# Rescheduling of the conformer convolution front end and its last channel tile, with a moved diagonal buffer, earlier early-weight splits and a split final store

A Trainium2 kernel in raw Bass, reviewed for correctness before it was run.

## The reference

~~~python
import jax, jax.numpy as jnp
from jax import lax
import numpy as np
D_MODEL = 1024
BATCH = 1
SEQ = 512
DEPTH = 2
N_MIXERS = 2
CONV_CH = D_MODEL
CONV_KERNEL = 31
GMLP_CHUNK = 128
GMLP_GROUPS = 8
GMLP_DFF = 2 * D_MODEL
GMLP_HALF = GMLP_DFF // 2
GMLP_GROUP_CH = GMLP_HALF // GMLP_GROUPS
FFN_HIDDEN = 2816
FFN_CONV = 3
DEEPNORM_ALPHA = (2.0 * DEPTH) ** 0.25
DEEPNORM_BETA = (8.0 * DEPTH) ** -0.25
LN_EPS = 1e-5
N_CONV_LAYERS = (DEPTH + 1) // 2
N_GMLP_LAYERS = DEPTH // 2
kernel_name = "hybrid_conformer_gmlp_deepnorm"
def layer_norm(x, g, b):
    xf = x.astype(jnp.float32)
    mu = jnp.mean(xf, axis=-1, keepdims=True)
    xc = xf - mu
    var = jnp.mean(xc * xc, axis=-1, keepdims=True)
    y = xc * lax.rsqrt(var + LN_EPS)
    return (y * g.astype(jnp.float32) + b.astype(jnp.float32)).astype(x.dtype)
def causal_depthwise_conv(x, w, b):
    k, c = w.shape
    y = lax.conv_general_dilated(
        x, w[:, None, :].astype(x.dtype), window_strides=(1,), padding=[(k - 1, 0)],
        dimension_numbers=("NWC", "WIO", "NWC"), feature_group_count=c)
    return y + b
def conformer_conv_module(x, w_in, b_in, w_dw, b_dw, ln_g, ln_b, w_out, b_out):
    h = x @ w_in + b_in
    a, gate = jnp.split(h, 2, axis=-1)
    h = a * jax.nn.sigmoid(gate)
    h = causal_depthwise_conv(h, w_dw, b_dw)
    h = jax.nn.silu(layer_norm(h, ln_g, ln_b))
    return h @ w_out + b_out
def chunked_spatial_gating(x, w_in, b_in, ln_g, ln_b, w_s, b_s, w_out, b_out):
    bsz, t, _ = x.shape
    z = jax.nn.gelu(x @ w_in + b_in, approximate=False)
    u, v = jnp.split(z, 2, axis=-1)
    v = layer_norm(v, ln_g, ln_b)
    n_chunks = t // GMLP_CHUNK
    v = v.reshape(bsz, n_chunks, GMLP_CHUNK, GMLP_GROUPS, GMLP_GROUP_CH)
    mask = jnp.tril(jnp.ones((GMLP_CHUNK, GMLP_CHUNK), dtype=bool))
    w_causal = jnp.where(mask[None], w_s, jnp.zeros((), w_s.dtype))
    s = jnp.einsum("gts,bnsgc->bntgc", w_causal, v) + b_s.T[:, :, None]
    s = s.reshape(bsz, t, GMLP_HALF)
    return (u * s) @ w_out + b_out
def conv_ffn(x, w_up, b_up, w_dw, b_dw, w_down, b_down):
    h = x @ w_up + b_up
    h = causal_depthwise_conv(h, w_dw, b_dw)
    g, val = jnp.split(h, 2, axis=-1)
    return (jax.nn.silu(g) * val) @ w_down + b_down
def setup_inputs(seed: int = 0) -> dict:
    key = jax.random.key(seed)
    ks = iter(jax.random.split(key, 32))
    def nrm(shape, std):
        return jax.random.normal(next(ks), shape, jnp.float32) * std
    def xavier_out(shape):
        fan_in, fan_out = shape[-2], shape[-1]
        return nrm(shape, DEEPNORM_BETA * (2.0 / (fan_in + fan_out)) ** 0.5)
    na, nb, d = N_CONV_LAYERS, N_GMLP_LAYERS, D_MODEL
    inp = {}
    inp["x"] = nrm((BATCH, SEQ, d), 1.0)
    inp["conv_w_in"] = nrm((na, d, 2 * CONV_CH), d ** -0.5)
    inp["conv_b_in"] = nrm((na, 2 * CONV_CH), 0.02)
    inp["conv_w_dw"] = nrm((na, CONV_KERNEL, CONV_CH), CONV_KERNEL ** -0.5)
    inp["conv_b_dw"] = nrm((na, CONV_CH), 0.02)
    inp["conv_ln_g"] = 1.0 + nrm((na, CONV_CH), 0.05)
    inp["conv_ln_b"] = nrm((na, CONV_CH), 0.02)
    inp["conv_w_out"] = xavier_out((na, CONV_CH, d))
    inp["conv_b_out"] = nrm((na, d), 0.02)
    inp["gmlp_w_in"] = nrm((nb, d, GMLP_DFF), d ** -0.5)
    inp["gmlp_b_in"] = nrm((nb, GMLP_DFF), 0.02)
    inp["gmlp_ln_g"] = 1.0 + nrm((nb, GMLP_HALF), 0.05)
    inp["gmlp_ln_b"] = nrm((nb, GMLP_HALF), 0.02)
    inp["gmlp_w_s"] = nrm((nb, GMLP_GROUPS, GMLP_CHUNK, GMLP_CHUNK), 0.5 * GMLP_CHUNK ** -0.5)
    inp["gmlp_b_s"] = 1.0 + nrm((nb, GMLP_GROUPS, GMLP_CHUNK), 0.1)
    inp["gmlp_w_out"] = xavier_out((nb, GMLP_HALF, d))
    inp["gmlp_b_out"] = nrm((nb, d), 0.02)
    inp["ffn_w_up"] = nrm((DEPTH, d, 2 * FFN_HIDDEN), d ** -0.5)
    inp["ffn_b_up"] = nrm((DEPTH, 2 * FFN_HIDDEN), 0.02)
    inp["ffn_w_dw"] = nrm((DEPTH, FFN_CONV, 2 * FFN_HIDDEN), FFN_CONV ** -0.5)
    inp["ffn_b_dw"] = nrm((DEPTH, 2 * FFN_HIDDEN), 0.02)
    inp["ffn_w_down"] = xavier_out((DEPTH, FFN_HIDDEN, d))
    inp["ffn_b_down"] = nrm((DEPTH, d), 0.02)
    inp["norm1_g"] = 1.0 + nrm((DEPTH, d), 0.05)
    inp["norm1_b"] = nrm((DEPTH, d), 0.02)
    inp["norm2_g"] = 1.0 + nrm((DEPTH, d), 0.05)
    inp["norm2_b"] = nrm((DEPTH, d), 0.02)
    return inp
def reference(x, conv_w_in, conv_b_in, conv_w_dw, conv_b_dw, conv_ln_g, conv_ln_b,
              conv_w_out, conv_b_out, gmlp_w_in, gmlp_b_in, gmlp_ln_g, gmlp_ln_b,
              gmlp_w_s, gmlp_b_s, gmlp_w_out, gmlp_b_out, ffn_w_up, ffn_b_up,
              ffn_w_dw, ffn_b_dw, ffn_w_down, ffn_b_down, norm1_g, norm1_b,
              norm2_g, norm2_b):
    for i in range(DEPTH):
        j = i // N_MIXERS
        if i % N_MIXERS == 0:
            y = conformer_conv_module(x, conv_w_in[j], conv_b_in[j], conv_w_dw[j], conv_b_dw[j],
                                      conv_ln_g[j], conv_ln_b[j], conv_w_out[j], conv_b_out[j])
        else:
            y = chunked_spatial_gating(x, gmlp_w_in[j], gmlp_b_in[j], gmlp_ln_g[j], gmlp_ln_b[j],
                                       gmlp_w_s[j], gmlp_b_s[j], gmlp_w_out[j], gmlp_b_out[j])
        x = layer_norm(DEEPNORM_ALPHA * x + y, norm1_g[i], norm1_b[i])
        y = conv_ffn(x, ffn_w_up[i], ffn_b_up[i], ffn_w_dw[i], ffn_b_dw[i],
                     ffn_w_down[i], ffn_b_down[i])
        x = layer_norm(DEEPNORM_ALPHA * x + y, norm2_g[i], norm2_b[i])
    return x
_drawn_inputs = setup_inputs
def setup_inputs(seed=0):
    import zlib
    import numpy as np
    out = dict(_drawn_inputs(seed))
    spreads = {}
    factors = {'conv_b_in': 8.0,
     'conv_b_dw': 6.127,
     'conv_ln_g': 4.127,
     'conv_ln_b': 8.0,
     'conv_b_out': 4.019,
     'gmlp_b_in': 8.0,
     'gmlp_ln_g': 8.0,
     'gmlp_ln_b': 42.643,
     'gmlp_b_out': 4.05,
     'ffn_b_up': 5.427,
     'ffn_b_dw': 5.555,
     'ffn_b_down': 2.798,
     'gmlp_b_s': 2.877}
    for name, (base, spread) in spreads.items():
        noise = np.random.default_rng([zlib.crc32(name.encode()), seed]).standard_normal(out[name].shape)
        drawn = base * np.exp(spread * noise) if base else spread * noise
        out[name] = __import__('jax').numpy.asarray(drawn.astype(out[name].dtype))
    for name, factor in factors.items():
        out[name] = (out[name] * factor).astype(out[name].dtype)
    return out
~~~

## The kernel before

This version passed the check below.

Parts that the change does not touch are left out, as marked.

~~~python
import concourse.bass as bass
from concourse import mybir
P = 128
D = 1024
SEQ = 512
DEPTH = 2
NT = SEQ // P
KD = D // P
HID = 2816
KH = HID // P
HALF = 512
TAPS = 31
PAD = TAPS - 1
FTAPS = 3
FPAD = FTAPS - 1
GROUPS = 8
ALPHA = (2.0 * DEPTH) ** 0.25
EPS = 1e-5
UNIT = 1024
U_CONV_IN = 0
U_CONV_OUT = U_CONV_IN + 2 * KD
U_UP0 = U_CONV_OUT + KD
U_DOWN0 = U_UP0 + 2 * KH
U_GV = U_DOWN0 + KH
U_GU = U_GV + KD
U_GOUT = U_GU + KD
U_UP1 = U_GOUT + KD
U_DOWN1 = U_UP1 + 2 * KH
UNITS = U_DOWN1 + KH
RAW = 4
RING = 4
LEAD = 3
LAST = 4
EARLY = (U_UP0, U_GV, U_UP1)
BEFORE_EARLY = (U_UP0 - 1, U_UP1 - 1)
IS_EARLY = [u in BEFORE_EARLY or any(e <= u < e + RING for e in EARLY) for u in range(UNITS)]
IN_RING = [u for u in range(UNITS) if not IS_EARLY[u]]
PE_TAPS = [11] * (KD - 1) + [17]
DV_TAPS = [TAPS - n for n in PE_TAPS]
C_CIN_B = 0
C_CDW_W = C_CIN_B + 2 * KD
C_CDW_B = C_CDW_W + KD * TAPS
C_CLN_G = C_CDW_B + KD
C_CLN_B = C_CLN_G + KD
C_GU_B = C_CLN_B + KD
C_FUP_B = C_GU_B + KD
C_FDW_W = C_FUP_B + DEPTH * KH * 2
C_FDW_B = C_FDW_W + DEPTH * KH * 2 * FTAPS
NPAR = C_FDW_B + DEPTH * KH * 2
(R_N1G, R_N1B, R_N2G, R_N2B, R_N3G, R_N3B, R_N4G, R_N4B, R_BO1, R_BO2, R_BO3, R_BO4,
 R_GVB, R_GLG, R_GLB, R_GBS, NROW) = range(17)
def build_trunk(nc, x_tm_d, x_fm_d, weights_d, params_d, rows_d, spatial_d, out_d):
    f32 = mybir.dt.float32
    f32r = mybir.dt.float32r
    ALU = mybir.AluOpType
    ACT = mybir.ActivationFunctionType
    base = (nc.sbuf_base + 63) // 64 * 64
    at = [base]
    def place(name, shape, dt, offset=None):
        size = 4
        for n in shape[1:]:
# ... lines 62 to 99 left out
    at[0] = h0
    CW = PAD + SEQ
    xraw = place("xraw", [P, KD, SEQ], f32)
    glu = place("glu", [P, 2, CW], f32)
    gluh = place("gluh", [P, 2, CW], f32r)
    glul = place("glul", [P, 2, CW], f32r)
    sig = place("sig", [P, SEQ], f32)
    a0 = at[0]
    acc = place("acc", [P, 2, SEQ], f32)
    dwh = place("dwh", [P, KD * TAPS], f32r, a0)
    cbuf = place("cbuf", [P, 2, SEQ], f32)
    dwl = place("dwl", [P, KD * TAPS], f32)
    diagh = [place(f"diagh{b}", [P, PE_TAPS[KD - 2 + b], P], f32r) for b in range(2)]
    diagl = [place(f"diagl{b}", [P, PE_TAPS[KD - 2 + b], P], f32r) for b in range(2)]
    ctm = place("ctm", [P, NT, D], f32)
    slb = place("slb", [P, 2, SEQ], f32)
    assert at[0] <= hend
    eh = place("eh", [P, RING, UNIT], f32r, h0 + 4096)
    el = place("el", [P, RING, UNIT], f32r, h0 + 49152)
    bh = place("bh", [P, UNIT], f32r, h0 + 36864)
    bl = place("bl", [P, UNIT], f32r, h0 + 36864 + 4096)
    scaled = place("scaled", [P, D], f32, h0)
    squares = place("squares", [P, D], f32, h0 + 20480)
    wsraw = place("wsraw", [P, GROUPS, P], f32, h0)
    vh = place("vh", [P, NT, D], f32r, h0 + 4096)
# ... lines 125 to 132 left out
    ps = nc.alloc_psum_tensor("ps", [P, 8, 512], f32)
# ... lines 134 to 180 left out
    PAD_TAPS = 2 * 2 * FTAPS
# ... lines 182 to 201 left out
    XC = X0 + KD
    XN = [XC + 2 * NT * (n + 1) for n in range(3)]
    B0 = [0, 0, 4, 4]
    B1 = [4, 4, 0, 0]
    def split_at(u):
        if u in BEFORE_EARLY:
            return bh[:, :], bl[:, :]
# ... lines 209 to 213 left out
    def wait_split(eng, u):
# ... lines 215 to 218 left out
        elif u == U_GV:
            eng.wait_ge(w_used, U_GV - LAST)
        elif u == U_UP1:
            eng.wait_ge(sp, GROUPS)
        elif not IS_EARLY[u] and IN_RING.index(u) >= RING:
            eng.wait_ge(w_used, IN_RING[IN_RING.index(u) - RING] + 1)
    block = nc.Block()
    block.__enter__()
    @block.sync
    def _(eng):
        def load(slot, unit):
            eng.dma_start(raw[:, slot, :], weights_d[bass.ds(unit, 1), :, :].rearrange("o p n -> p (o n)")
                          ).then_inc(raw_in[slot], 16)
        load(0, 0)
        for k in range(KD):
            eng.dma_start(xraw[:, k, :], x_fm_d[:, k, :]).then_inc(xfm_in[k], 16)
        load(1, 1)
        eng.dma_start(par[:, :], params_d).then_inc(par_in, 16)
        load(2, 2)
        load(3, 3)
        for u in range(RAW, 2 * RAW):
            eng.wait_ge(w_lo, u - RAW + 1)
            load(u - RAW, u)
            t = u - RAW
            eng.dma_start(res[:, t, :], x_tm_d[t * P:(t + 1) * P, :]).then_inc(xtm_in, 16)
        eng.dma_start(brow[:, :], rows_d[R_BO1:R_BO1 + 1, :].partition_broadcast(P)).then_inc(bo_in, 16)
        eng.dma_start(grow[:, :], rows_d[R_N1G:R_N1G + 1, :].partition_broadcast(P)).then_inc(norm_in, 16)
        eng.dma_start(brow_n[:, :], rows_d[R_N1B:R_N1B + 1, :].partition_broadcast(P)).then_inc(norm_in, 16)
        with eng.Fori(2, UNITS // RAW) as i:
            for s in range(RAW):
                eng.wait_ge(w_lo, i * RAW + (s - RAW + 1))
                load(s, i * RAW + s)
        for t in range(NT):
            eng.wait_ge(x_ok, 3 * NT + t + 1)
            eng.dma_start(out_d[t * P:(t + 1) * P, :], res[:, t, :]).then_inc(out_done, 16)
        eng.wait_ge(out_done, 16 * NT)
    @block.gpsimd
    def _(eng):
        def root(k, t, n):
            eng.wait_ge(eps_ok, k + 1)
            eng.tensor_tensor(rstd[:, t:t + n], veps[:, t:t + n], half_m[:, t:t + n], ALU.pow).then_inc(rstd_ok, 1)
        def mixer_root(k, seen, t, n):
            eng.wait_ge(var_ok, seen)
            eng.tensor_scalar(veps[:, t:t + n], mv[:, t:t + n, 1], EPS, None, ALU.add).then_inc(eps_ok, 1)
            root(k, t, n)
        def norm_root(k, seen, t):
            eng.wait_ge(sq_ok, seen)
            eng.tensor_scalar(veps[:, t:t + 1], sqs[:, t:t + 1], 1.0 / D, EPS, ALU.mult, ALU.add).then_inc(eps_ok, 1)
            root(k, t, 1)
        eng.memset(half_m[:, :], -0.5).then_inc(const_ok, 1)
# ... lines 269 to 274 left out
        for t in range(NT):
            eng.tensor_scalar(res[:, t, :], res[:, t, :], ALPHA, None, ALU.mult).then_inc(res_mul, 1)
            eng.wait_ge(res_mul, t + 1)
            eng.tensor_tensor(res[:, t, :], res[:, t, :], brow[:, :], ALU.add).then_inc(res0_ok, 1)
        mixer_root(0, 1, 0, NT)
        for n in range(2):
# ... lines 281 to 291 left out
    def _(eng):
        def his(units):
            for u in units:
                if u < UNITS:
                    wait_split(eng, u)
                    eng.wait_ge(raw_in[u % RAW], 16 + u // RAW * 16)
                    eng.activation(split_at(u)[0], raw[:, u % RAW, :], ACT.Copy).then_inc(w_hi, 1)
        def row(dst, r, s):
            eng.dma_start(dst, rows_d[r:r + 1, :].partition_broadcast(P)).then_inc(s, 16)
        def table_of(func):
            eng.activation(spare[:, :], half_m[:, :], func)
        eng.wait_ge(const_ok, 1)
        def norm_rows(n):
            row(grow[:, :], R_N1G + 2 * n, norm_in)
            row(brow_n[:, :], R_N1B + 2 * n, norm_in)
        table_of(ACT.Sigmoid)
        his([0])
        for k in range(KD):
            eng.wait_ge(xfm_in[k], 16)
            eng.activation(xh[:, k, :], xraw[:, k, :], ACT.Copy).then_inc(x_hi, 1)
        his(range(1, LEAD + 1))
        eng.wait_ge(par_in, 16)
        eng.wait_ge(const_ok, 3)
        def diagonals(j, part=None):
            n = PE_TAPS[j]
            if j == 0:
                eng.wait_ge(dw_ok, 2)
            if j >= 2:
                eng.wait_ge(dw_pe, j - 1)
            for q in (range(n), range(n // 2), range(n // 2, n))[0 if part is None else 1 + part]:
                c = j * TAPS + DV_TAPS[j] + q
                eng.activation(diagh[j % 2][:, q, :], ident[:, :], ACT.Copy, scale=par[:, C_CDW_W + c:C_CDW_W + c + 1])
                last = eng.activation(diagl[j % 2][:, q, :], ident[:, :], ACT.Copy, scale=dwl[:, c:c + 1])
            if part != 0:
                last.then_inc(diag, 1)
        def ct_out(j):
            eng.wait_ge(ct_pe, j + 1)
            eng.activation(ctm[:, :, j * P:(j + 1) * P],
                           ps[:, 6 + j % 2, :].rearrange("p (t n) -> p t n", t=NT), ACT.Copy).then_inc(ct_ok, 1)
        for j in range(KD):
            if j > 0:
                his([2 * j + LEAD])
            eng.wait_ge(w_used, 2 * j + 1)
            if j >= 1:
                eng.wait_ge(glu_s, j)
            b = C_CIN_B + KD + j
            eng.activation(sig[:, :], ps[:, 2 * j % 4, :], ACT.Sigmoid, bias=par[:, b:b + 1]).then_inc(gate_s, 1)
            if j == 0:
                diagonals(0, 0)
            else:
                his([2 * j + 1 + LEAD])
            eng.wait_ge(glu_s, j + 1)
            if j >= 2:
                eng.wait_ge(dw_pe, j - 1)
            eng.activation(gluh[:, j % 2, PAD:CW], glu[:, j % 2, PAD:CW], ACT.Copy).then_inc(glu_hi, 1)
            if j == 0:
                diagonals(0, 1)
                his([1 + LEAD])
            if j >= 2:
                ct_out(j - 2)
            if j + 1 < KD:
                diagonals(j + 1)
        eng.wait_ge(res0_ok, NT)
        row(brow[:, :], R_BO2, bo_in)
        ct_out(KD - 2)
        table_of(ACT.Silu)
        eng.wait_ge(ct_stat, 1)
        ct_out(KD - 1)
        ahead = {0: U_CONV_OUT + 3, 3: U_CONV_OUT + 4, 5: U_CONV_OUT + 5, 7: U_CONV_OUT + 6}
        for k in range(KD):
            eng.wait_ge(zt, k + 1)
            if k >= 2:
                eng.wait_ge(x_lo, X0 + k - 1)
            eng.activation(slb[:, k % 2, :], ps[:, 4 + k % 2, :], ACT.Silu, scale=par[:, C_CLN_G + k:C_CLN_G + k + 1],
                           bias=par[:, C_CLN_B + k:C_CLN_B + k + 1]).then_inc(sl, 1)
            eng.wait_ge(sl, k + 1)
            eng.activation(xh[:, k, :], slb[:, k % 2, :], ACT.Copy).then_inc(x_hi, 1)
# ... lines 369 to 375 left out
        def block_hi(n, t, q):
            eng.wait_ge(xt, 2 * (n * NT + t) + q + 1)
            eng.activation(xh[:, 4 * q:4 * q + 4, t * P:(t + 1) * P],
                           ps[:, B0[n] + 2 * (t % 2) + q, :].rearrange("p (k n) -> p k n", k=4), ACT.Copy).then_inc(x_hi, 1)
        def norm(n):
            for t in range(NT):
                if n < 3 and t > 0:
                    block_hi(n, t - 1, 0)
                squared(n, t)
                if n < 3:
                    if t > 0:
                        block_hi(n, t - 1, 1)
                    if t in (0, NT - 1):
                        his([EARLY[n] + (2 if t == 0 else 3)])
            if n < 3:
                block_hi(n, NT - 1, 0)
                block_hi(n, NT - 1, 1)
        def ffn_up(layer, u0, bank0):
            first_tap = PAD_TAPS * (layer + 1) + 6 * KH * layer
            slot0 = IN_RING.index(u0 + RING) % RING
            def tile(i, q, ahead):
                pair = i * 2 + q
                done = first_tap + 6 * q
                ahead(2 * q)
                for v, (buf, signal) in enumerate(((gpad, g_in), (vpad, v_in))):
                    eng.wait_ge(w_used, i * 4 + (u0 + 2 * q + v + 1))
                    eng.wait_ge(tap, i * 12 + (done - 3 + 3 * v))
                    c = pair * 2 + (C_FUP_B + 2 * KH * layer + v)
                    eng.activation(buf[:, FPAD:], ps[:, bank0 + 2 * q + v, :], ACT.Identity,
                                   bias=par[:, bass.ds(c, 1)]).then_inc(signal, 1)
                    if v == 0:
                        ahead(2 * q + 1)
# ... lines 408 to 413 left out
            with eng.Fori(1, KH // 2) as i:
                def ahead(c):
                    slot, part = (slot0 + c + LEAD) % RING, (u0 + c + LEAD) % RAW
                    eng.wait_ge(w_used, i * 4 + (u0 + c + LEAD - RING + 1))
                    eng.wait_ge(raw_in[part], i * 16 + 16 * ((u0 + c + LEAD) // RAW + 1))
                    eng.activation(wh[:, slot, :], raw[:, part, :], ACT.Copy).then_inc(w_hi, 1)
                for q in range(2):
# ... lines 421 to 428 left out
        norm(1)
        eng.wait_ge(w_used, U_GV)
        row(gvrow[:, :], R_GVB, gv_in)
        row(glg[:, :], R_GLG, gm_in)
        row(glb[:, :], R_GLB, gm_in)
        eng.wait_ge(x_ok, 2 * NT)
        eng.dma_start(wsraw[:, :, :], spatial_d).then_inc(gm_in, 16)
        row(bsrow[:, :, :].rearrange("p g t -> p (g t)"), R_GBS, gm_in)
        norm_rows(2)
        for h in range(2):
            for t in range(NT):
                eng.wait_ge(v_ev, h * NT + t + 1)
                eng.activation(vtm[:, t, h * HALF:(h + 1) * HALF], vtm[:, t, h * HALF:(h + 1) * HALF], ACT.Gelu).then_inc(v_gelu, 1)
                if h == 0:
                    his([U_GV + 4 + t])
# ... lines 444 to 448 left out
        def gelu_u(j):
            eng.wait_ge(w_used, U_GU + j + 1)
            eng.activation(uu[:, j, :], ps[:, 4 + j % 4, :], ACT.Gelu, bias=par[:, C_GU_B + j:C_GU_B + j + 1]).then_inc(u_gelu, 1)
        for j in range(KD - 1):
            gelu_u(j)
# ... lines 454 to 459 left out
        for g in range(GROUPS):
            eng.wait_ge(us_s, g + 1)
            if g == 0:
                eng.wait_ge(w_used, U_GU + KD)
            eng.activation(xh[:, g, :], uu[:, g, :], ACT.Copy).then_inc(us_hi, 1)
            if g == 0:
# ... lines 466 to 478 left out
    def _(eng):
        def los(units):
            for u in units:
                if u < UNITS:
                    wait_split(eng, u)
                    eng.wait_ge(w_hi, u + 1)
                    h, l = split_at(u)
                    eng.tensor_tensor(l, raw[:, u % RAW, :], h.bitcast(f32), ALU.subtract).then_inc(w_lo, 1)
        seq = [0]
        def stat(ins):
            seq[0] += 1
            ins.then_inc(st_ok, 1)
            return seq[0]
        eng.memset(glu[:, :, 0:PAD], 0.0).then_inc(dw_ok, 1)
        eng.memset(gluh[:, :, 0:PAD].bitcast(f32), 0.0)
        eng.memset(glul[:, :, 0:PAD].bitcast(f32), 0.0)
        los([0])
        for k in range(KD):
            eng.wait_ge(x_hi, k + 1)
            eng.tensor_tensor(xl[:, k, :], xraw[:, k, :], xh[:, k, :].bitcast(f32), ALU.subtract).then_inc(x_lo, 1)
        los([1])
        eng.wait_ge(par_in, 16)
        n = stat(eng.tensor_copy(dwh[:, :], par[:, C_CDW_W:C_CDW_W + KD * TAPS]))
        eng.wait_ge(st_ok, n)
        eng.tensor_tensor(dwl[:, :], par[:, C_CDW_W:C_CDW_W + KD * TAPS], dwh[:, :].bitcast(f32), ALU.subtract).then_inc(dw_ok, 1)
        los([2])
        taps_before = 0
        for j in range(KD):
            if j < KD - 1:
                los([2 * j + LEAD])
            eng.wait_ge(gate_s, j + 1)
            eng.wait_ge(w_used, 2 * j + 2)
            eng.scalar_tensor_tensor(out=glu[:, j % 2, PAD:CW], in0=ps[:, (2 * j + 1) % 4, :], scalar=par[:, C_CIN_B + j:C_CIN_B + j + 1],
                                     in1=sig[:, :], op0=ALU.add, op1=ALU.mult).then_inc(glu_s, 1)
            if 0 < j < KD - 1:
                los([2 * j + 1 + LEAD])
            eng.wait_ge(glu_hi, j + 1)
            eng.tensor_tensor(glul[:, j % 2, PAD:CW], glu[:, j % 2, PAD:CW], gluh[:, j % 2, PAD:CW].bitcast(f32),
                              ALU.subtract).then_inc(glu_lo, 1)
            for k in range(DV_TAPS[j]):
                c = C_CDW_W + j * TAPS + k
                if k == 0:
                    eng.tensor_scalar(acc[:, 0, :], glu[:, j % 2, 0:SEQ], par[:, c:c + 1],
                                      par[:, C_CDW_B + j:C_CDW_B + j + 1], ALU.mult, ALU.add).then_inc(dw_tap, 1)
                elif k == 1:
                    eng.tensor_scalar(acc[:, 1, :], glu[:, j % 2, 1:1 + SEQ], par[:, c:c + 1], None, ALU.mult).then_inc(dw_tap, 1)
                else:
                    eng.wait_ge(dw_tap, taps_before + k - 1)
                    eng.scalar_tensor_tensor(out=acc[:, k % 2, :], in0=glu[:, j % 2, k:k + SEQ], scalar=par[:, c:c + 1],
                                             in1=acc[:, k % 2, :], op0=ALU.mult, op1=ALU.add).then_inc(dw_tap, 1)
            taps_before += DV_TAPS[j]
            if j == 0:
                los([1 + LEAD])
            if j == 5:
# ... lines 533 to 543 left out
            if j >= 2:
                eng.wait_ge(ct_pe, j - 1)
            eng.tensor_tensor(cbuf[:, j % 2, :], acc[:, 0, :], ps[:, 4 + j % 2, :], ALU.add).then_inc(conv_c, 1)
        eng.wait_ge(ct_pe, KD)
        for t in range(NT):
# ... lines 549 to 558 left out
        def normalized(pair):
            for t in range(NT):
                c = ctm[:, t, 2 * pair * P:2 * (pair + 1) * P]
                eng.tensor_scalar(c, c, mv[:, t, 0:1], rstd[:, t:t + 1], ALU.subtract, ALU.mult).then_inc(zc, 1)
        for pair in range(3):
            normalized(pair)
        ahead = {0: U_CONV_OUT + 3, 3: U_CONV_OUT + 4, 5: U_CONV_OUT + 5, 7: U_CONV_OUT + 6}
        for k in range(KD):
            eng.wait_ge(x_hi, X0 + k + 1)
            eng.tensor_tensor(xl[:, k, :], slb[:, k % 2, :], xh[:, k, :].bitcast(f32), ALU.subtract).then_inc(x_lo, 1)
            if k == 0:
                los([U_CONV_OUT + 2])
# ... lines 571 to 580 left out
        def first_halves(n, u_half):
            eng.wait_ge(w_used, u_half)
            if n == 0:
                eng.wait_ge(res0_ok, NT)
            for t in range(NT):
                half_sum(n, t, 0)
        def second_half(n, t, u_end):
            if t < NT - 1:
                eng.wait_ge(blk, blk_of[n] + t + 1)
            else:
                eng.wait_ge(w_used, u_end)
            eng.wait_ge(st_ok, half_sum(n, t, 1))
            eng.tensor_scalar(negm[:, t:t + 1], sums[:, t, 0:1], sums[:, t, 1:2], -1.0 / D, ALU.add, ALU.mult).then_inc(mean_ok, 1)
            if t == 0:
                eng.wait_ge(norm_in, 32 * (n + 1))
            eng.wait_ge(mean_ok, n * NT + t + 1)
            eng.scalar_tensor_tensor(out=scaled[:, :], in0=res[:, t, :], scalar=negm[:, t:t + 1], in1=grow[:, :],
                                     op0=ALU.add, op1=ALU.mult).then_inc(nrm, 1)
            if n < 3 and t > 0:
                block_lo(n, t - 1)
            eng.wait_ge(nrm, n * NT + t + 1)
            eng.wait_ge(rstd_ok, 1 + n * NT + t + 1 + (NT if n >= 2 else 0))
            eng.scalar_tensor_tensor(out=res[:, t, :], in0=scaled[:, :], scalar=rstd[:, t:t + 1], in1=brow_n[:, :],
                                     op0=ALU.mult, op1=ALU.add).then_inc(x_ok, 1)
        def block_lo(n, t):
            for q in range(2):
                eng.wait_ge(x_hi, XC + n * 2 * NT + 2 * t + q + 1)
                eng.tensor_tensor(xl[:, 4 * q:4 * q + 4, t * P:(t + 1) * P],
                                  ps[:, B0[n] + 2 * (t % 2) + q, :].rearrange("p (k n) -> p k n", k=4),
                                  xh[:, 4 * q:4 * q + 4, t * P:(t + 1) * P].bitcast(f32), ALU.subtract).then_inc(x_lo, 1)
        def norm(n, u_end):
            for t in range(NT):
                second_half(n, t, u_end)
                if n < 3 and t in (0, NT - 1):
                    los([EARLY[n] + (2 if t == 0 else 3)])
            if n < 3:
                block_lo(n, NT - 1)
        def residual(n):
            eng.wait_ge(bo_in, 16 * (n + 1))
            for t in range(NT):
                eng.scalar_tensor_tensor(out=res[:, t, :], in0=res[:, t, :], scalar=ALPHA, in1=brow[:, :],
                                         op0=ALU.mult, op1=ALU.add).then_inc(res_ok, 1)
        def ffn_up(layer, u0):
            slot0 = IN_RING.index(u0 + RING) % RING
            first_tap = PAD_TAPS * (layer + 1) + 6 * KH * layer
            eng.wait_ge(x_ok, (2 * layer + 1) * NT)
            eng.memset(gpad[:, 0:FPAD], 0.0).then_inc(tap, PAD_TAPS // 2)
            eng.memset(vpad[:, 0:FPAD], 0.0).then_inc(tap, PAD_TAPS // 2)
            eng.wait_ge(tap, first_tap)
            def tile(i, q, ahead):
# ... lines 631 to 633 left out
                for v, (buf, sums_v, signal) in enumerate(((gpad, gacc, g_in), (vpad, vacc, v_in))):
                    eng.wait_ge(signal, pair + (layer * KH + 1))
                    cb = pair * 2 + (C_FDW_B + 2 * KH * layer + v)
                    for k in range(FTAPS):
                        cw = pair * (2 * FTAPS) + (C_FDW_W + FTAPS * (2 * KH * layer + v) + FTAPS - 1 - k)
                        off = FPAD - k
                        if k == 0:
                            eng.tensor_scalar(sums_v[:, :], buf[:, off:off + SEQ], par[:, bass.ds(cw, 1)], par[:, bass.ds(cb, 1)],
                                              ALU.mult, ALU.add).then_inc(tap, 1)
                        else:
                            eng.wait_ge(tap, i * 12 + (done + 3 * v + k))
                            eng.scalar_tensor_tensor(out=sums_v[:, :], in0=buf[:, off:off + SEQ], scalar=par[:, bass.ds(cw, 1)],
                                                     in1=sums_v[:, :], op0=ALU.mult, op1=ALU.add).then_inc(tap, 1)
                eng.wait_ge(tap, i * 12 + (done + 6))
                eng.wait_ge(gs, pair + (layer * KH + 1))
                eng.tensor_tensor(prod[:, :], gacc[:, :], vacc[:, :], ALU.mult).then_inc(pr, 1)
                ahead(2 * q + 1)
                eng.wait_ge(h_hi, pair + (layer * KH + 1))
                eng.tensor_tensor(hl[:, bass.ds(pair, 1), :].rearrange("p o n -> p (o n)"), prod[:, :],
                                  hh[:, bass.ds(pair, 1), :].rearrange("p o n -> p (o n)").bitcast(f32), ALU.subtract).then_inc(h_lo, 1)
            for q in range(2):
                tile(0, q, lambda c: los([u0 + c + LEAD] if c else []))
            residual(2 * layer + 1)
            with eng.Fori(1, KH // 2) as i:
                def ahead(c):
                    slot, part = (slot0 + c + LEAD) % RING, (u0 + c + LEAD) % RAW
                    eng.wait_ge(w_hi, i * 4 + (u0 + c + LEAD + 1))
                    eng.tensor_tensor(wl[:, slot, :], raw[:, part, :], wh[:, slot, :].bitcast(f32), ALU.subtract).then_inc(w_lo, 1)
                for q in range(2):
                    tile(i, q, ahead)
# ... lines 664 to 673 left out
        for h in range(2):
            for t in range(NT):
                if h == 0 and t < NT - 1:
                    eng.wait_ge(blk, 2 * (NT - 1) + t + 1)
                else:
                    eng.wait_ge(w_used, U_GV + 4 * (h + 1))
                cols = slice(h * HALF, (h + 1) * HALF)
                eng.tensor_tensor(vtm[:, t, cols], ps[:, 4 - 4 * h + t, :], gvrow[:, cols], ALU.add).then_inc(v_ev, 1)
                if h == 0:
                    los([U_GV + 4 + t])
# ... lines 684 to 697 left out
        for t in range(NT):
# ... lines 699 to 703 left out
            eng.scalar_tensor_tensor(out=vtm[:, t, :], in0=vtm[:, t, :], scalar=rstd[:, t:t + 1], in1=glb[:, :],
                                     op0=ALU.mult, op1=ALU.add).then_inc(v_n, 1)
            los([U_GU + 4 + t])
            eng.wait_ge(v_hi, t + 1)
            eng.tensor_tensor(vl[:, t, :], vtm[:, t, :], vh[:, t, :].bitcast(f32), ALU.subtract).then_inc(v_lo, 1)
            if t == 0:
                eng.wait_ge(ws_hi, 1)
                eng.tensor_tensor(wsl[:, :, :], wsraw[:, :, :], wsh[:, :, :].bitcast(f32), ALU.subtract).then_inc(ws_lo, 1)
        def gated(g):
            eng.wait_ge(sp, g + 1)
            bias = bsrow[:, g:g + 1, :].broadcast_to([P, NT, P])
            s_g = ps[:, g % 4, :].rearrange("p (n t) -> p n t", n=NT)
            eng.tensor_tensor(s_g, s_g, bias, ALU.add).then_inc(sp_b, 1)
            eng.wait_ge(sp_b, g + 1)
            eng.wait_ge(u_gelu, g + 1)
            eng.tensor_tensor(uu[:, g, :], ps[:, g % 4, :], uu[:, g, :], ALU.mult).then_inc(us_s, 1)
        los(range(U_GU + 8, U_GU + 10))
        gated(0)
        gated(1)
        los([U_GU + 10])
        for g in range(GROUPS):
            eng.wait_ge(us_hi, g + 1)
            eng.tensor_tensor(xl[:, g, :], uu[:, g, :], xh[:, g, :].bitcast(f32), ALU.subtract).then_inc(us_lo, 1)
            if g + 2 < GROUPS:
                gated(g + 2)
            if g == 1:
                los([U_GOUT + 3])
            if g % 2 and g >= 3:
                los([U_GOUT + 4 + (g - 3) // 2])
        los(range(U_GOUT + 7, U_UP1 + 2))
        first_halves(2, U_GOUT + 4)
        norm(2, U_UP1)
        ffn_up(1, U_UP1)
        ffn_down(3, U_DOWN1)
    @block.tensor
    def _(eng):
        def up(w, bank, cols=slice(0, SEQ), before=None):
            w_h, w_l = w
            for k in range(KD):
                if before is not None:
                    before(k)
                a, b = w_h[:, k * P:(k + 1) * P], w_l[:, k * P:(k + 1) * P]
                eng.matmul(ps[:, bank, cols], a, xh[:, k, cols], start=(k == 0), stop=False)
                eng.matmul(ps[:, bank, cols], a, xl[:, k, cols], start=False, stop=False)
                mm = eng.matmul(ps[:, bank, cols], b, xh[:, k, cols], start=False, stop=(k == KD - 1))
            return mm
        def down(u, c, t, bank, st_h, st_l, k, first, last):
            h, l = split_at(u)
            w_h, w_l = h[:, c * HALF:(c + 1) * HALF], l[:, c * HALF:(c + 1) * HALF]
            s_h, s_l = st_h[:, k, t * P:(t + 1) * P], st_l[:, k, t * P:(t + 1) * P]
            eng.matmul(ps[:, bank + t, :], s_h, w_h, start=first, stop=False)
            eng.matmul(ps[:, bank + t, :], s_h, w_l, start=False, stop=False)
            return eng.matmul(ps[:, bank + t, :], s_l, w_h, start=False, stop=last)
        def down_by_k(u0, n, bank, st_h, st_l, k0, kn, before=None):
            for i in range(n):
                eng.wait_ge(w_lo, u0 + i + 1)
                for c in range(2):
                    k = k0 + 2 * i + c
                    if before is not None:
                        before(k)
                    for t in range(NT):
                        mm = down(u0 + i, c, t, bank, st_h, st_l, k, k == 0, k == kn - 1)
                mm.then_inc(w_used, 1)
        def down_by_block(u0, n, bank, st_h, st_l, k0, kn, after, before=None):
            for t in range(NT):
                if before is not None:
                    before(t)
                for i in range(n):
                    if t == 0:
                        eng.wait_ge(w_lo, u0 + i + 1)
                    for c in range(2):
                        k = k0 + 2 * i + c
                        mm = down(u0 + i, c, t, bank, st_h, st_l, k, k == 0, k == kn - 1)
                    if t == NT - 1:
                        mm.then_inc(w_used, 1)
                if t < NT - 1:
                    mm.then_inc(blk, 1)
                after(t)
        def unit_conv(u):
            j = u // 2
            eng.wait_ge(w_lo, u + 1)
            if j >= 2:
                eng.wait_ge(glu_s if u % 2 else gate_s, j - 1)
            def before(k):
                if u == 0:
                    eng.wait_ge(x_lo, k + 1)
            up(split_at(u), u % 4, before=before).then_inc(w_used, 1)
        def taps(j):
            eng.wait_ge(glu_lo, j + 1)
            eng.wait_ge(diag, j + 1)
            if j >= 2:
                eng.wait_ge(conv_c, j - 1)
            b, n = j % 2, PE_TAPS[j]
            for q in range(n):
                k = DV_TAPS[j] + q
                eng.matmul(ps[:, 4 + b, :], diagh[b][:, q, :], gluh[:, b, k:k + SEQ], start=(q == 0), stop=False)
                eng.matmul(ps[:, 4 + b, :], diagh[b][:, q, :], glul[:, b, k:k + SEQ], start=False, stop=False)
                mm = eng.matmul(ps[:, 4 + b, :], diagl[b][:, q, :], gluh[:, b, k:k + SEQ], start=False, stop=(q == n - 1))
            mm.then_inc(dw_pe, 1)
        def to_tm(j):
            eng.wait_ge(conv_c, j + 1)
            if j >= 2:
                eng.wait_ge(ct_ok, j - 1)
            for t in range(NT):
                mm = eng.transpose(ps[:, 6 + j % 2, t * P:(t + 1) * P], cbuf[:, j % 2, t * P:(t + 1) * P], ident[:, :])
            mm.then_inc(ct_pe, 1)
        def busy(n, bank):
            for _ in range(n):
                eng.transpose(ps[:, bank, 0:P], ident[:, :], ident[:, :])
        eng.wait_ge(const_ok, 3)
        busy(26, 7)
        for j in range(KD + 2):
            if j < KD:
                unit_conv(2 * j)
            if j >= 2:
                to_tm(j - 2)
            if 1 <= j <= KD:
                taps(j - 1)
            if j < KD:
                unit_conv(2 * j + 1)
        busy(32, 0)
        def to_fm(k):
            if k % 2 == 0:
                eng.wait_ge(zc, NT * (k // 2 + 1))
            if k >= 2:
                eng.wait_ge(sl, k - 1)
            for t in range(NT):
                mm = eng.transpose(ps[:, 4 + k % 2, t * P:(t + 1) * P], ctm[:, t, k * P:(k + 1) * P], ident[:, :])
            mm.then_inc(zt, 1)
        def conv_tile(k):
            if k == 0:
                to_fm(0)
                to_fm(1)
                busy(16, 0)
            elif k + 1 < KD:
                to_fm(k + 1)
            eng.wait_ge(x_lo, X0 + k + 1)
        def block_fm(n, t):
            eng.wait_ge(x_ok, n * NT + t + 1)
            for q in range(2):
                if t >= 2:
                    eng.wait_ge(x_lo, XC + n * 2 * NT + 2 * (t - 2) + q + 1)
                elif t == 0 and q == 0:
                    eng.wait_ge(mean_ok, n * NT + 1)
                for k in range(4):
                    mm = eng.transpose(ps[:, B0[n] + 2 * (t % 2) + q, k * P:(k + 1) * P],
                                       res[:, t, (4 * q + k) * P:(4 * q + k + 1) * P], ident[:, :])
                mm.then_inc(xt, 1)
        def after(n):
            def f(t):
# ... lines 854 to 856 left out
        def wait_x(n, t):
            eng.wait_ge(x_lo, XC + n * 2 * NT + 2 * (t + 1))
        down_by_k(U_CONV_OUT, 4, 0, xh, xl, 0, KD, conv_tile)
        down_by_block(U_CONV_OUT + 4, 4, 4, xh, xl, 0, KD, after(0))
        def ffn(layer, n, u_up, u_down):
            mid = SEQ // 2
            wait_x(n - 1, 1)
            for c in range(3):
                if c == 2:
                    block_fm(n - 1, NT - 1)
                eng.wait_ge(w_lo, u_up + c + 1)
                up(split_at(u_up + c), B1[n - 1] + c, slice(0, mid))
            wait_x(n - 1, NT - 1)
            for c in range(4):
                eng.wait_ge(w_lo, u_up + c + 1)
                up(split_at(u_up + c), B1[n - 1] + c, slice(mid if c < 3 else 0, SEQ)).then_inc(w_used, 1)
            slot0 = IN_RING.index(u_up + RING) % RING
            with eng.Fori(1, KH // 2) as i:
                for c in range(4):
                    eng.wait_ge(w_lo, i * 4 + (u_up + c + 1))
                    eng.wait_ge(tap, i * 12 + (PAD_TAPS * layer + 6 * KH * layer + 3 * c + 1))
                    slot = (slot0 + c) % RING
                    up((wh[:, slot, :], wl[:, slot, :]), B1[n - 1] + c).then_inc(w_used, 1)
            def hidden(k):
                eng.wait_ge(h_lo, layer * KH + k + 1)
# ... lines 882 to 885 left out
        def last_block(t):
            if t == 0:
                block_fm(1, NT - 1)
        down_by_block(U_GV, 4, 4, xh, xl, 0, KD, last_block, lambda t: wait_x(1, t))
        down_by_k(U_GV + 4, 4, 0, xh, xl, 0, KD)
        def spatial(g):
# ... lines 892 to 896 left out
            for n in range(NT):
# ... lines 898 to 901 left out
                mm = eng.matmul(o, b, wsh[:, g, :], start=False, stop=True)
            mm.then_inc(sp, 1)
        for j in range(KD):
            eng.wait_ge(w_lo, U_GU + j + 1)
            if j < 4:
                eng.wait_ge(v_ev, j + 1)
            else:
                eng.wait_ge(u_gelu, j - 3)
            up(split_at(U_GU + j), 4 + j % 4).then_inc(w_used, 1)
            if j >= KD - 2:
                spatial(2 * (j - KD + 2))
# ... lines 913 to 923 left out
def kernel(**inputs):
# ... lines 925 to 967 left out
    args = [nc.dram_tensor(k, v.shape, mybir.dt.from_np(v.dtype), kind="ExternalInput").ap() for k, v in arrays.items()]
    out = nc.dram_tensor("d_out", (SEQ, D), mybir.dt.float32, kind="ExternalOutput").ap()
# ... lines 970 to 973 left out
~~~

## The change

The change shortens the start and end of the convolution stage. The second weight unit is loaded and split midway through the activation tiles, so TensorE can work on unit 1 while the last tiles arrive. The last channel tile gives 19 taps to TensorE, its gating moves into VectorE's tap loop for tile 6, and the transpose of tile 6 runs inside the last tap group. `diagh1` moves onto the dead `xraw` area to make room, the fourth early weight unit is split one row block sooner, and the last output block is normalized and stored in two halves.

~~~diff
--- before.py
+++ after.py
@@ -29,15 +29,17 @@
 UNITS = U_DOWN1 + KH
 RAW = 4
 RING = 4
 LEAD = 3
+X_FIRST = 4
 LAST = 4
 EARLY = (U_UP0, U_GV, U_UP1)
 BEFORE_EARLY = (U_UP0 - 1, U_UP1 - 1)
 IS_EARLY = [u in BEFORE_EARLY or any(e <= u < e + RING for e in EARLY) for u in range(UNITS)]
 IN_RING = [u for u in range(UNITS) if not IS_EARLY[u]]
-PE_TAPS = [11] * (KD - 1) + [17]
+PE_TAPS = [11] * (KD - 1) + [19]
 DV_TAPS = [TAPS - n for n in PE_TAPS]
+LAST_AT = 9
 C_CIN_B = 0
 C_CDW_W = C_CIN_B + 2 * KD
 C_CDW_B = C_CDW_W + KD * TAPS
 C_CLN_G = C_CDW_B + KD
@@ -108,9 +110,10 @@
     acc = place("acc", [P, 2, SEQ], f32)
     dwh = place("dwh", [P, KD * TAPS], f32r, a0)
     cbuf = place("cbuf", [P, 2, SEQ], f32)
     dwl = place("dwl", [P, KD * TAPS], f32)
-    diagh = [place(f"diagh{b}", [P, PE_TAPS[KD - 2 + b], P], f32r) for b in range(2)]
+    diagh = [place("diagh0", [P, PE_TAPS[KD - 2], P], f32r),
+             place("diagh1", [P, PE_TAPS[KD - 1], P], f32r, h0)]
     diagl = [place(f"diagl{b}", [P, PE_TAPS[KD - 2 + b], P], f32r) for b in range(2)]
     ctm = place("ctm", [P, NT, D], f32)
     slb = place("slb", [P, 2, SEQ], f32)
     assert at[0] <= hend
@@ -230,10 +233,11 @@
             eng.dma_start(raw[:, slot, :], weights_d[bass.ds(unit, 1), :, :].rearrange("o p n -> p (o n)")
                           ).then_inc(raw_in[slot], 16)
         load(0, 0)
         for k in range(KD):
+            if k == X_FIRST:
+                load(1, 1)
             eng.dma_start(xraw[:, k, :], x_fm_d[:, k, :]).then_inc(xfm_in[k], 16)
-        load(1, 1)
         eng.dma_start(par[:, :], params_d).then_inc(par_in, 16)
         load(2, 2)
         load(3, 3)
         for u in range(RAW, 2 * RAW):
@@ -249,10 +253,14 @@
                 eng.wait_ge(w_lo, i * RAW + (s - RAW + 1))
                 load(s, i * RAW + s)
         for t in range(NT):
             eng.wait_ge(x_ok, 3 * NT + t + 1)
-            eng.dma_start(out_d[t * P:(t + 1) * P, :], res[:, t, :]).then_inc(out_done, 16)
-        eng.wait_ge(out_done, 16 * NT)
+            if t < NT - 1:
+                eng.dma_start(out_d[t * P:(t + 1) * P, :], res[:, t, :]).then_inc(out_done, 16)
+        eng.dma_start(out_d[SEQ - P:SEQ, 0:HALF], res[:, NT - 1, 0:HALF]).then_inc(out_done, 16)
+        eng.wait_ge(x_ok, 4 * NT + 1)
+        eng.dma_start(out_d[SEQ - P:SEQ, HALF:D], res[:, NT - 1, HALF:D]).then_inc(out_done, 16)
+        eng.wait_ge(out_done, 16 * (NT + 1))
     @block.gpsimd
     def _(eng):
         def root(k, t, n):
             eng.wait_ge(eps_ok, k + 1)
@@ -308,9 +316,11 @@
         his([0])
         for k in range(KD):
             eng.wait_ge(xfm_in[k], 16)
             eng.activation(xh[:, k, :], xraw[:, k, :], ACT.Copy).then_inc(x_hi, 1)
-        his(range(1, LEAD + 1))
+            if k == X_FIRST:
+                his([1])
+        his(range(2, LEAD + 1))
         eng.wait_ge(par_in, 16)
         eng.wait_ge(const_ok, 3)
         def diagonals(j, part=None):
             n = PE_TAPS[j]
@@ -328,30 +338,34 @@
             eng.wait_ge(ct_pe, j + 1)
             eng.activation(ctm[:, :, j * P:(j + 1) * P],
                            ps[:, 6 + j % 2, :].rearrange("p (t n) -> p t n", t=NT), ACT.Copy).then_inc(ct_ok, 1)
         for j in range(KD):
-            if j > 0:
+            if 0 < j < KD - 1:
                 his([2 * j + LEAD])
             eng.wait_ge(w_used, 2 * j + 1)
             if j >= 1:
                 eng.wait_ge(glu_s, j)
             b = C_CIN_B + KD + j
             eng.activation(sig[:, :], ps[:, 2 * j % 4, :], ACT.Sigmoid, bias=par[:, b:b + 1]).then_inc(gate_s, 1)
             if j == 0:
                 diagonals(0, 0)
-            else:
+            elif j < KD - 1:
                 his([2 * j + 1 + LEAD])
             eng.wait_ge(glu_s, j + 1)
             if j >= 2:
                 eng.wait_ge(dw_pe, j - 1)
             eng.activation(gluh[:, j % 2, PAD:CW], glu[:, j % 2, PAD:CW], ACT.Copy).then_inc(glu_hi, 1)
+            if j in (0, KD - 1):
+                diagonals(j, 1)
             if j == 0:
-                diagonals(0, 1)
                 his([1 + LEAD])
             if j >= 2:
                 ct_out(j - 2)
-            if j + 1 < KD:
+            if j + 1 < KD - 1:
                 diagonals(j + 1)
+            elif j + 1 == KD - 1:
+                diagonals(j + 1, 0)
+        his([U_CONV_OUT + 1, U_CONV_OUT + 2])
         eng.wait_ge(res0_ok, NT)
         row(brow[:, :], R_BO2, bo_in)
         ct_out(KD - 2)
         table_of(ACT.Silu)
@@ -384,10 +398,10 @@
                 squared(n, t)
                 if n < 3:
                     if t > 0:
                         block_hi(n, t - 1, 1)
-                    if t in (0, NT - 1):
-                        his([EARLY[n] + (2 if t == 0 else 3)])
+                    if t in (0, 2):
+                        his([EARLY[n] + 2 + t // 2])
             if n < 3:
                 block_hi(n, NT - 1, 0)
                 block_hi(n, NT - 1, 1)
         def ffn_up(layer, u0, bank0):
@@ -495,29 +509,38 @@
         los([0])
         for k in range(KD):
             eng.wait_ge(x_hi, k + 1)
             eng.tensor_tensor(xl[:, k, :], xraw[:, k, :], xh[:, k, :].bitcast(f32), ALU.subtract).then_inc(x_lo, 1)
-        los([1])
+            if k == X_FIRST:
+                los([1])
         eng.wait_ge(par_in, 16)
         n = stat(eng.tensor_copy(dwh[:, :], par[:, C_CDW_W:C_CDW_W + KD * TAPS]))
         eng.wait_ge(st_ok, n)
         eng.tensor_tensor(dwl[:, :], par[:, C_CDW_W:C_CDW_W + KD * TAPS], dwh[:, :].bitcast(f32), ALU.subtract).then_inc(dw_ok, 1)
         los([2])
+        def gated_channels(j):
+            eng.wait_ge(gate_s, j + 1)
+            eng.wait_ge(w_used, 2 * j + 2)
+            eng.scalar_tensor_tensor(out=glu[:, j % 2, PAD:CW], in0=ps[:, (2 * j + 1) % 4, :], scalar=par[:, C_CIN_B + j:C_CIN_B + j + 1],
+                                     in1=sig[:, :], op0=ALU.add, op1=ALU.mult).then_inc(glu_s, 1)
+        def gated_low(j):
+            eng.wait_ge(glu_hi, j + 1)
+            eng.tensor_tensor(glul[:, j % 2, PAD:CW], glu[:, j % 2, PAD:CW], gluh[:, j % 2, PAD:CW].bitcast(f32),
+                              ALU.subtract).then_inc(glu_lo, 1)
         taps_before = 0
         for j in range(KD):
             if j < KD - 1:
                 los([2 * j + LEAD])
-            eng.wait_ge(gate_s, j + 1)
-            eng.wait_ge(w_used, 2 * j + 2)
-            eng.scalar_tensor_tensor(out=glu[:, j % 2, PAD:CW], in0=ps[:, (2 * j + 1) % 4, :], scalar=par[:, C_CIN_B + j:C_CIN_B + j + 1],
-                                     in1=sig[:, :], op0=ALU.add, op1=ALU.mult).then_inc(glu_s, 1)
-            if 0 < j < KD - 1:
-                los([2 * j + 1 + LEAD])
-            eng.wait_ge(glu_hi, j + 1)
-            eng.tensor_tensor(glul[:, j % 2, PAD:CW], glu[:, j % 2, PAD:CW], gluh[:, j % 2, PAD:CW].bitcast(f32),
-                              ALU.subtract).then_inc(glu_lo, 1)
+                gated_channels(j)
+                if j > 0:
+                    los([2 * j + 1 + LEAD])
+                gated_low(j)
             for k in range(DV_TAPS[j]):
                 c = C_CDW_W + j * TAPS + k
+                if j == KD - 2 and k == LAST_AT:
+                    gated_channels(KD - 1)
+                if j == KD - 2 and k == LAST_AT + 2:
+                    gated_low(KD - 1)
                 if k == 0:
                     eng.tensor_scalar(acc[:, 0, :], glu[:, j % 2, 0:SEQ], par[:, c:c + 1],
                                       par[:, C_CDW_B + j:C_CDW_B + j + 1], ALU.mult, ALU.add).then_inc(dw_tap, 1)
                 elif k == 1:
@@ -599,10 +622,12 @@
             if n < 3 and t > 0:
                 block_lo(n, t - 1)
             eng.wait_ge(nrm, n * NT + t + 1)
             eng.wait_ge(rstd_ok, 1 + n * NT + t + 1 + (NT if n >= 2 else 0))
-            eng.scalar_tensor_tensor(out=res[:, t, :], in0=scaled[:, :], scalar=rstd[:, t:t + 1], in1=brow_n[:, :],
-                                     op0=ALU.mult, op1=ALU.add).then_inc(x_ok, 1)
+            last = n == 3 and t == NT - 1
+            for c in ((slice(0, HALF), slice(HALF, D)) if last else (slice(0, D),)):
+                eng.scalar_tensor_tensor(out=res[:, t, c], in0=scaled[:, c], scalar=rstd[:, t:t + 1], in1=brow_n[:, c],
+                                         op0=ALU.mult, op1=ALU.add).then_inc(x_ok, 1)
         def block_lo(n, t):
             for q in range(2):
                 eng.wait_ge(x_hi, XC + n * 2 * NT + 2 * t + q + 1)
                 eng.tensor_tensor(xl[:, 4 * q:4 * q + 4, t * P:(t + 1) * P],
@@ -610,10 +635,10 @@
                                   xh[:, 4 * q:4 * q + 4, t * P:(t + 1) * P].bitcast(f32), ALU.subtract).then_inc(x_lo, 1)
         def norm(n, u_end):
             for t in range(NT):
                 second_half(n, t, u_end)
-                if n < 3 and t in (0, NT - 1):
-                    los([EARLY[n] + (2 if t == 0 else 3)])
+                if n < 3 and t in (0, 2):
+                    los([EARLY[n] + 2 + t // 2])
             if n < 3:
                 block_lo(n, NT - 1)
         def residual(n):
             eng.wait_ge(bo_in, 16 * (n + 1))
@@ -736,13 +761,11 @@
         ffn_up(1, U_UP1)
         ffn_down(3, U_DOWN1)
     @block.tensor
     def _(eng):
-        def up(w, bank, cols=slice(0, SEQ), before=None):
+        def up(w, bank, cols=slice(0, SEQ), tiles=range(KD)):
             w_h, w_l = w
-            for k in range(KD):
-                if before is not None:
-                    before(k)
+            for k in tiles:
                 a, b = w_h[:, k * P:(k + 1) * P], w_l[:, k * P:(k + 1) * P]
                 eng.matmul(ps[:, bank, cols], a, xh[:, k, cols], start=(k == 0), stop=False)
                 eng.matmul(ps[:, bank, cols], a, xl[:, k, cols], start=False, stop=False)
                 mm = eng.matmul(ps[:, bank, cols], b, xh[:, k, cols], start=False, stop=(k == KD - 1))
@@ -783,19 +806,30 @@
             j = u // 2
             eng.wait_ge(w_lo, u + 1)
             if j >= 2:
                 eng.wait_ge(glu_s if u % 2 else gate_s, j - 1)
-            def before(k):
-                if u == 0:
-                    eng.wait_ge(x_lo, k + 1)
-            up(split_at(u), u % 4, before=before).then_inc(w_used, 1)
-        def taps(j):
+            up(split_at(u), u % 4).then_inc(w_used, 1)
+        def first_units():
+            eng.wait_ge(w_lo, 1)
+            for k in range(X_FIRST + 1):
+                eng.wait_ge(x_lo, k + 1)
+                up(split_at(0), 0, tiles=[k])
+            eng.wait_ge(w_lo, 2)
+            up(split_at(1), 1, tiles=range(X_FIRST))
+            for k in range(X_FIRST + 1, KD):
+                eng.wait_ge(x_lo, k + 1)
+                mm = up(split_at(0), 0, tiles=[k])
+            mm.then_inc(w_used, 1)
+            up(split_at(1), 1, tiles=range(X_FIRST, KD)).then_inc(w_used, 1)
+        def taps(j, amid=None):
             eng.wait_ge(glu_lo, j + 1)
             eng.wait_ge(diag, j + 1)
             if j >= 2:
                 eng.wait_ge(conv_c, j - 1)
             b, n = j % 2, PE_TAPS[j]
             for q in range(n):
+                if amid is not None and q == n // 2:
+                    amid()
                 k = DV_TAPS[j] + q
                 eng.matmul(ps[:, 4 + b, :], diagh[b][:, q, :], gluh[:, b, k:k + SEQ], start=(q == 0), stop=False)
                 eng.matmul(ps[:, 4 + b, :], diagh[b][:, q, :], glul[:, b, k:k + SEQ], start=False, stop=False)
                 mm = eng.matmul(ps[:, 4 + b, :], diagl[b][:, q, :], gluh[:, b, k:k + SEQ], start=False, stop=(q == n - 1))
@@ -811,17 +845,20 @@
             for _ in range(n):
                 eng.transpose(ps[:, bank, 0:P], ident[:, :], ident[:, :])
         eng.wait_ge(const_ok, 3)
         busy(26, 7)
-        for j in range(KD + 2):
-            if j < KD:
-                unit_conv(2 * j)
+        first_units()
+        for j in range(1, KD):
+            unit_conv(2 * j)
+            if j == KD - 1:
+                unit_conv(2 * j + 1)
             if j >= 2:
                 to_tm(j - 2)
-            if 1 <= j <= KD:
-                taps(j - 1)
-            if j < KD:
+            taps(j - 1)
+            if j < KD - 1:
                 unit_conv(2 * j + 1)
+        taps(KD - 1, lambda: to_tm(KD - 2))
+        to_tm(KD - 1)
         busy(32, 0)
         def to_fm(k):
             if k % 2 == 0:
                 eng.wait_ge(zc, NT * (k // 2 + 1))
~~~

## The check

The check is the build for the chip, then a run in the instruction-level simulator with its race detector on. The run must end, and the outputs must be finite and agree with the reference within bounds. The ways it can end:

A. it passes
B. a data race: two accesses to the same memory (SBUF, PSUM or DRAM) that nothing orders, a PSUM bank conflict among them
C. a semaphore race: a wait that different increments can meet, or an increment or clear that is not ordered with a wait and can change what the wait sees
D. deadlock or hang: instructions wait on each other for ever, whether the build finds the cycle, the simulator stops, or the run times out
E. NaN or inf turns up in an output or on the way
F. wrong values: finite, but they differ from the reference by more than the check allows
G. a read of memory that was never written or still holds another tile's data, or an access out of bounds
H. the build refuses the kernel: no space, an operand or instruction that the hardware rules do not allow, or a check of the builder such as low-precision accumulation
I. the chip stops the program with an error

## The review, before the run

**Buffer aliasing.** `diagh1` is now 19·512 = 9728 bytes at `h0`, over `xraw[:, 0..4]`.
- Its first writer is ScalarE's `diagonals(1)` at the end of j=0. By then ScalarE has passed `eng.wait_ge(w_used, 2 * j + 1)`. TensorE raises `w_used` to 1 only after `eng.wait_ge(x_lo, k + 1)` for k=7, so every VectorE read of `xraw` is complete.
- `diagh1` also lies under `scaled` and `eh` slots 0 and 1. The visible writers of `scaled` and of early units 26 and 27 come after `taps(7)` and the `zt` transposes. Units 24 and 25 must come after the k loop, because `ahead` ends at unit 22.
- Removing `diagh1` from the sequence moves `ctm` down to about `h0+61.6K`. `el` slot 3 (61440..65536) now overlaps `ctm`. That slot is written in `norm(0)`, after all `to_fm` reads. Slots 0 to 2 end at 61440, below `ctm`.
- `diagl1` is sized 19, and the largest tap index is 7·31+12+18 = 247 of 248.

**Split order.** ScalarE's `his` sequence is 0, 1, 2, 3, 4, 5, …, 15, 16, then 17 and 18 after the loop. No unit is skipped or repeated. The visible VectorE `los` order keeps the same numbering. Unit 1 is loaded before `xraw` 4, and both engines split it after tile 4, so the waits on `w_hi` and `w_lo` cannot cross. Early units +2 and +3 now come at t=0 and t=2 on both engines.

**`first_units`.** Unit 0 runs k=0..4 in bank 0 and unit 1 runs k=0..3 in bank 1. Each then finishes, unit 0 first. `start` and `stop` stay at k=0 and k=7 of each bank. The open groups are in different banks, and the PSUM page of the Trainium skill confines a start flag's clearing to its own bank. `w_used` still reaches 1, then 2.

**Deadlock around tile 7.** VectorE blocks in tile 6 at k=9 for `gate_s`≥8 and `w_used`≥16.
- TensorE needs `w_lo`≥16 (unit 15, split at the top of tile 6), `gate_s`≥6 and `glu_s`≥6. All are available.
- ScalarE reaches `sig(7)` after `ct_out(4)` and after `diagonals(7, 0)`, which needs `dw_pe`≥6. None of these needs tile 6's `conv_c`.
- `gated_low(7)` needs `glu_hi`≥8, which needs only `glu_s`≥8 and `dw_pe`≥6.
- `to_tm(6)` inside `taps(7)` waits for `conv_c`≥7, reached once `taps(6)` is done. It writes bank 6 while the tap group is open in bank 5, and `ct_ok`≥5 protects bank 6.
- `diag` still counts eight.

**PSUM.** Unit 14 uses bank 2 after `gate_s`≥6. Unit 15 uses bank 3 after `glu_s`≥6. Both match the previous readers, tile 5.

**Buffers of tile 7.** `glu[:, 1]` was last read by tile 5's taps and by ScalarE's `glu_hi` 6, both earlier. `glul[:, 1]` is protected through `dw_pe`≥6. `sig` is rewritten only after `glu_s`≥7.

**Final store.** `x_ok` ends at 17. The sync engine waits for 16 before the first half and 17 before the second. `out_done` receives 3+2 DMAs, 80 in all, equal to `16 * (NT + 1)`. No visible wait on `x_ok` on another engine exceeds 12.

**Numerics.** The three-term split is unchanged. Moving two taps to TensorE changes only rounding.

**Least trusted place.** The start of VectorE's j=7 loop. Before, gating waits separated tile 6's `cbuf` add, which reads `acc[:, 0, :]`, from tile 7's k=0 write of `acc[:, 0, :]`. Now the two are adjacent with no semaphore. This is a write after a read on one in-order engine. The VectorE page's stale-data warning concerns a read after a write, and it describes the next operation as held until the pipe drains. Every read-after-write on `acc` among the taps keeps its `dw_tap` wait. It would fail only if the race detector demands a semaphore here too.

Chances: A 0.80, B 0.11, C 0.01, D 0.03, E 0.01, F 0.02, G 0.01, H 0.01, I 0.00.

Forecast: A.

## The result

The version failed with a data race.

~~~text
RaceCondition: Single-core race (core 0)
WRITE(acc_82) without proper synchronization with prior op READ(acc_82) which is DVE instruction #204, but this WRITE is only synchronized with DVE instructions through #203.
Prior Instruction I-1767 : DVE TensorTensor wait:S[ct_pe]>=5 out=[dt.float32@cbuf_84_set:[[1024, 128], [1, 512]]] in=[dt.float32@acc_82_set:[[1024, 128], [1, 512]], dt.float32@ps_set+2048:[[4096, 128], [1, 512]]] op=AluOpType.add  update:S[conv_c]++1
Current Instruction I-1768 : DVE TensorScalarPtr out=[dt.float32@acc_82_set:[[1024, 128], [1, 512]]] in=[dt.float32@glu_78_set+542:[[1084, 128], [1, 512]], dt.float32@par_55_set+233:[[736, 128], [1, 1]], dt.float32@par_55_set+271:[[736, 128], [1, 1]]] op0=AluOpType.mult reverse0=False op1=AluOpType.add reverse1=False apply_transpose=False is_tensor_scalar_addr=False is_scalar_tensor_tensor=False is_tensor_tensor_scan=False negate_second_output=False  update:S[dw_tap]++1
~~~

## The repair

A later version passed the same check. Against the failing version:

~~~diff
--- before.py
+++ after.py
@@ -535,18 +535,20 @@
                     los([2 * j + 1 + LEAD])
                 gated_low(j)
             for k in range(DV_TAPS[j]):
                 c = C_CDW_W + j * TAPS + k
                 if j == KD - 2 and k == LAST_AT:
                     gated_channels(KD - 1)
                 if j == KD - 2 and k == LAST_AT + 2:
                     gated_low(KD - 1)
                 if k == 0:
+                    if j > 0:
+                        eng.wait_ge(conv_c, j)
                     eng.tensor_scalar(acc[:, 0, :], glu[:, j % 2, 0:SEQ], par[:, c:c + 1],
                                       par[:, C_CDW_B + j:C_CDW_B + j + 1], ALU.mult, ALU.add).then_inc(dw_tap, 1)
                 elif k == 1:
                     eng.tensor_scalar(acc[:, 1, :], glu[:, j % 2, 1:1 + SEQ], par[:, c:c + 1], None, ALU.mult).then_inc(dw_tap, 1)
                 else:
                     eng.wait_ge(dw_tap, taps_before + k - 1)
                     eng.scalar_tensor_tensor(out=acc[:, k % 2, :], in0=glu[:, j % 2, k:k + SEQ], scalar=par[:, c:c + 1],
                                              in1=acc[:, k % 2, :], op0=ALU.mult, op1=ALU.add).then_inc(dw_tap, 1)
             taps_before += DV_TAPS[j]
~~~

## Why

The fault lies in VectorE's loop over channel tiles, at the step from tile 6 to tile 7. The end of each trip reads `acc[:, 0, :]`:

`eng.tensor_tensor(cbuf[:, j % 2, :], acc[:, 0, :], ps[:, 4 + j % 2, :], ALU.add).then_inc(conv_c, 1)`

The first tap of the next trip (`k == 0`) overwrites `acc[:, 0, :]` with `eng.tensor_scalar(acc[:, 0, :], glu[:, j % 2, 0:SEQ], ...`. That is a write after a read, with both instructions on VectorE.

The message fixes the trips.
- The prior add waits for `S[ct_pe]>=5`. The code waits for `j - 1`, so j is 6. It reads `ps` at offset 2048, which is 4·512, bank 4, as `4 + j % 2` gives for j=6.
- The current write reads `par` at 233 and 271. `C_CDW_W` is 16 and 16 + 7·31 = 233. `C_CDW_B` is 16 + 248 = 264, and 264 + 7 = 271. It reads `glu` at 542, which is `CW`, the second half. So j is 7 and k is 0.

Before the change, each trip put a round trip between the two. VectorE wrote `glu` and raised `glu_s`. ScalarE waited for `glu_s`, copied to `gluh` and raised `glu_hi`. VectorE then waited for `glu_hi` at j + 1. The `glu` write came after the previous tile's add in VectorE's queue, so the detector, which passed that version, took that wait to cover the add as well. Nothing said so: the order of `acc` rested on waits meant for `glu`.

The change guards this with `if j < KD - 1:` and runs tile 7's gating inside tile 6's taps, at `k == LAST_AT` and `k == LAST_AT + 2`. The `glu_hi` wait for tile 7 now precedes tile 6's add and cannot cover it. The `los` call at the top of the trip is skipped for j=7 as well. No visible wait stands between the add and the write, and the tool says that the write is ordered only through #203, while the add is #204.

Tiles 1 to 6 still gate at the top of their trips, so their `glu_hi` round trip still covers the preceding add.

The repair adds two lines under `if k == 0:`, namely `if j > 0:` and `eng.wait_ge(conv_c, j)`. The add raises `conv_c` once per trip, so at j=7 the wait needs seven increments, and the seventh is tile 6's add. The add that raises it stands earlier in the same queue, so the wait adds no hang of its own. It is a true completion wait on the read, so it supplies the missing order and does not hide it from the checker. On trips 1 to 6 it adds nothing that this hazard needs.

The printed repair has no other changed line, and the repaired version passed. The moved `diagh1`, the `first_units` order, the early splits, the split store and the tap counts were therefore not what this check rejected.

The evidence does not show which wait reaches #203. The visible `dw_tap` waits lag the last tap, so that wait is probably among the lines left out after the tap loop. A repair that applies the wait only at `j == KD - 1` should also do (not run).

## On a chip

Nothing shown settles whether a chip would give wrong data. The Trainium skill's Vector engine page measures stale data for unsynchronised read-after-write pairs on that engine and says that an instruction which is not held starts before the earlier one has drained, but it gives no measurement for a write after a read. Harm is unproven, and the checker's objection is the only failure seen.

## The review in hindsight

The review found the exact place, named it as least trusted and gave B 0.11, but chose A.

The step that went wrong is the trust drawn from "This is a write after a read on one in-order engine", which is true in itself, and from "it describes the next operation as held until the pipe drains". In-order issue was taken as completion. The closing condition, that the race detector might demand "a semaphore here too", is what came about. The same Vector engine page says that an operation which is not held starts earlier. Its model of holding compares start quadrants. Both instructions here start at partition 0 and the add has no pointer scalar, so by that model the write is not held.

The review also saw that "gating waits separated" the two before the change. Following them through `glu_s` and `glu_hi` would have shown an order that runs through the completion of a VectorE instruction behind the add, not only through issue order. The change took away the only visible such order for tile 7, and the check includes a race detector. The conclusions of the other sections stand as far as this check shows: the repaired version passed with those parts untouched.

## What to carry to other kernels

When work is hoisted out of a loop trip, list every hazard that its waits ordered, including buffers those waits never name. A round trip through another engine can be the only thing proving that an earlier instruction on the same engine has finished. The race detector used here refused a same-engine write after a read on VectorE that had no completion wait. Wait on the reader's own semaphore at the point where the buffer is used again.
